# A change to a kernel

A Trainium2 kernel in Tile. Each change is traced through the code before it is run; then its result is given, and at the end why.

## The inputs

From the reference program:

~~~python
D_MODEL = 1024
BATCH = 1
SEQ = 512
DEPTH = 1
MIX_WIDTH = D_MODEL
GMLP_WIDTH = MIX_WIDTH // 2
RWKV_WIDTH = MIX_WIDTH - GMLP_WIDTH
HEAD_DIM = 64
GMLP_HEADS = GMLP_WIDTH // HEAD_DIM
RWKV_HEADS = RWKV_WIDTH // HEAD_DIM
CHUNK = 128
DECAY_LORA = 32
ICLR_LORA = 32
GATE_LORA = 96
RWKV_PROJ = 3 * RWKV_WIDTH + DECAY_LORA + ICLR_LORA + GATE_LORA
IN_WIDTH = 2 * GMLP_WIDTH + RWKV_PROJ
N_GROUPS = 4
EXPERTS_PER_GROUP = 8
N_EXPERTS = N_GROUPS * EXPERTS_PER_GROUP
TOP_K = 2
EXPERT_HIDDEN = 512
MOE_BLOCK = 128
RMS_EPS = 1e-6
LN_EPS = 1e-5
GN_EPS = 64e-5
DEPTH_2 = 2
PLE_DIM = 256
N_EVEN = (DEPTH_2 + 1) // 2
N_ODD = DEPTH_2 // 2
SSD_HEADS = 16
SSD_HEAD_DIM = 64
SSD_INNER = SSD_HEADS * SSD_HEAD_DIM
SSD_GROUPS = 2
SSD_HPG = SSD_HEADS // SSD_GROUPS
SSD_STATE = 128
SSD_CONV = 4
SSD_CHUNK = 128
SSD_XBC = SSD_INNER + 2 * SSD_GROUPS * SSD_STATE
SC_DIM = 1024
SC_CONV = 3
MIX_IN = SSD_INNER + SSD_XBC + SSD_HEADS + 3 * SC_DIM
MIX_OUT = SSD_INNER + SC_DIM
def setup_inputs(seed=0):
    out = dict(first_inputs(seed))
    for name, value in second_inputs(seed + 1).items():
        if name != "x":
            out[name + "_2"] = value
    return out
def setup_inputs(seed=0):
    import zlib
    import numpy as np
    out = dict(_drawn_inputs(seed))
    spreads = {}
    factors = {'ada_b': 4.974,
     'norm1_g': 3.462,
     'gmlp_ln_w': 7.621,
     'gmlp_ln_b': 29.05,
     'gmlp_bs': 3.46,
     'rwkv_w2': 6.962,
     'rwkv_a0': 2.727,
     'rwkv_k_k': 26.138,
     'rwkv_k_a': 5.449,
     'rwkv_gn_w': 27.071,
     'rwkv_gn_b': 46.335,
     'norm2_g': 3.524,
     'router_group_b': 8.0,
     'router_expert_b': 22.628,
     'ssd_conv_b_2': 8.0,
     'ssd_d_2': 4.399,
     'ssd_norm_w_2': 29.595,
     'b_qkv_2': 8.0,
     'attn_sinks_2': 8.0,
     'b_o_2': 5.052,
     'b_ple_gate_2': 8.0}
    for name, (base, spread) in spreads.items():
        noise = np.random.default_rng([zlib.crc32(name.encode()), seed]).standard_normal(out[name].shape)
        drawn = base * np.exp(spread * noise) if base else spread * noise
        out[name] = jnp.asarray(drawn.astype(out[name].dtype))
    for name, factor in factors.items():
        out[name] = (out[name] * factor).astype(out[name].dtype)
    return out
~~~

## The kernel

This version passes the check below. Parts that the changes do not touch are left out, as marked.

~~~python
import math
from contextlib import ExitStack
from itertools import zip_longest
import numpy as np
import concourse.bass as bass
import concourse.tile as tile
from concourse import mybir
F32 = mybir.dt.float32
F32R = mybir.dt.float32r
BF16 = mybir.dt.bfloat16
I32 = mybir.dt.int32
U32 = mybir.dt.uint32
AF = mybir.ActivationFunctionType
OP = mybir.AluOpType
AX = mybir.AxisListType
PSUM = bass.MemoryType.PSUM
T = 512
WT = 1024
D = 1024
DC = D // 128
# ... lines 21 to 38 left out
WIN_GROUPS = [np.arange(_zr + 1536, _zr + 1664), np.arange(_zr + 1568, _zr + 1696)]
for _j in range(4):
    WIN_GROUPS += [np.arange(_zr + o + 128 * _j, _zr + o + 128 * _j + 128) for o in (0, 512, 1024)]
WIN_GROUPS += [np.arange(512 + 256 * _j, 768 + 256 * _j) for _j in range(2)]
WIN_GROUPS += [np.arange(128 * _j, 128 * _j + 128) for _j in range(4)]
# ... lines 44 to 46 left out
def pack_cols(w, groups):
# ... lines 48 to 53 left out
    return np.concatenate(out, axis=1)
CONST = {}
def _const_array(which):
    p = np.arange(128)[:, None]
    q = np.arange(128)[None, :]
    ph, q64 = p % 64, np.arange(64)[None, :]
    row = lambda v: np.broadcast_to(np.asarray(v, np.float32)[None, :], (128, len(v)))
    if which == "c0":
        parts = [("ident", (p == q)), ("ones", np.ones((128, 128))), ("su", (p <= q))]
    elif which == "c1":
        parts = [
            ("bd", (p // 64 == q // 64)),
            ("i64", (ph == q64)),
            ("mu64", (ph < q64)),
            ("mui64", (ph <= q64)),
        ]
        for s in (2, 4, 8, 16, 32):
            parts.append((f"lv{s}", (ph // (2 * s) == q64 // (2 * s)) & (ph % (2 * s) >= s) & (q64 % (2 * s) < s)))
        parts.append(("lv1", ph // 2 == q64 // 2))
        parts.append(("cstart", np.broadcast_to(np.arange(T)[None, :] % 64 != 0, (128, T))))
    elif which == "c2":
# ... lines 75 to 81 stand in the diff
            ("tok", np.arange(4)[None, :] * 128 + p),
        ]
    elif which == "c3":
        j = np.arange(256)[None, :]
        parts = [("band", np.where((j >= p + 1) & (j <= p + 128), 0.0, -1.0e30))]
    n = 0
    for name, a in parts:
        CONST[name] = (which, n, a.shape[1])
        n += a.shape[1]
    return np.concatenate([np.asarray(a, np.float32) for _, a in parts], axis=1)
CONSTS = {n: _const_array(n) for n in ("c0", "c1", "c2", "c3")}
QPERM = np.concatenate([np.arange(64 * h, 64 * h + 64) for c_ in range(2) for i_ in range(4)
                        for h in (8 * c_ + i_, 8 * c_ + 4 + i_)])
def lay_out(inp):
    a = {k: np.asarray(v) for k, v in inp.items()}
    f = {}
    def pv(v):
        return np.asarray(v).reshape(-1, 128).T
    mu = a["rwkv_mu"][0]
    cols = {
# ... lines 102 to 107 left out
        "conv_b": pv(a["ssd_conv_b_2"]), "dskip": pv(np.repeat(a["ssd_d_2"][0], 64)), "ssd_g": pv(a["ssd_norm_w_2"]),
# ... lines 109 to 116 left out
    f["pv"] = np.concatenate([cols[n] for n in PV], axis=1)
# ... lines 118 to 121 left out
    f["wa2"] = np.concatenate([a["rwkv_w2"][0], a["rwkv_a2"][0]], axis=0)
    f["g2"] = a["rwkv_g2"][0]
    f["ln_rows"] = np.concatenate([a["gmlp_ln_w"], a["gmlp_ln_b"]], axis=1)
# ... lines 125 to 127 left out
    f["w_out_a"] = pack_cols(wo[:WOUT_A * 128], [np.arange(m * 128, m * 128 + 128) for m in range(8)])
    f["w_out_b"] = wo[WOUT_A * 128:]
    f["rw"] = np.concatenate([a["router_group_w"][0], a["router_expert_w"][0]], axis=1)
    f["rb"] = np.concatenate([a["router_group_b"], a["router_expert_b"]], axis=1).T
# ... lines 132 to 135 left out
    f["w_mix"] = np.concatenate([wm[:, :2560], wm[:, 2576:]], axis=1)
    f["rows2"] = np.concatenate([a["ssd_dt_bias_2"], a["ssd_a_log_2"], a["attn_sinks_2"], a["b_qkv_2"][:, 1280:]], axis=1)
    f["w_omix"] = a["w_out_mix_2"][0]
    wq = a["w_qkv_2"][0]
    f["w_qkv"] = np.concatenate([wq[:, QPERM], wq[:, 1024:]], axis=1)
# ... lines 141 to 144 left out
    return {k: np.ascontiguousarray(v) for k, v in f.items()}
class Core:
# ... lines 147 to 159 left out
    def c(self, n):
        w, o, m = CONST[n]
        return self.cst[w][:, o:o + m]
# ... lines 163 to 165 left out
    def open_x(self):
        self.xs = ExitStack()
        self.xp = self.xs.enter_context(self.tc.tile_pool(name="xp", bufs=1, side="right", reuse_waits="tile"))
        self.x = self.xp.tile([128, DC, T], F32, name="x")
    def close_x(self):
        self.xs.close()
    def banks(self, **n):
# ... lines 173 to 176 left out
        self.psp = {k: self.psx.enter_context(self.tc.tile_pool(name="ps_" + k, bufs=v, space=PSUM))
                    for k, v in n.items()}
    def weights(self, es, raw, hi, lo):
        self.raw, self.hip, self.lop = ([es.enter_context(self.tc.tile_pool(name=n, bufs=b, reuse_waits="tile"))]
                                        for n, b in (("raw", raw), ("hip", hi), ("lop", lo)))
    def mm(self):
        return self.psp["mm"].tile([128, T], F32, name="mm")
    def aux(self, tag="aux"):
        return self.psp[tag].tile([128, T], F32, name=tag)
# ... lines 186 to 210 left out
    def mm3(self, ps, w, xh, xl, start, stop):
        nc = self.nc
        h, l = w
        nc.tensor.matmul(ps, h, xh, start=start, stop=False)
        nc.tensor.matmul(ps, h, xl, start=False, stop=False)
        nc.tensor.matmul(ps, l, xh, start=False, stop=stop)
    def split(self, src, xh, xl):
        self.nc.scalar.activation(xh, src, AF.Copy)
        self.nc.vector.tensor_tensor(xl, src, xh, op=OP.subtract)
    def linear(self, ws, x, evac, k_outer=False):
        n = ws[0][0].shape[1]
        nm = n // 128
        K = len(ws)
        sl = lambda w, m: (w[0][:, m * 128:(m + 1) * 128], w[1][:, m * 128:(m + 1) * 128])
        if k_outer:
            ps = [self.mm() for _ in range(nm)]
# ... lines 227 to 231 left out
        else:
            for m in range(nm):
                ps = self.mm()
# ... lines 235 to 248 left out
class Weave:
    HOP = 0.15
    def __init__(self):
        self.now, self.done, self.tasks, self.beats, self.free = 0.0, set(), [], [], dict(v=0.0, a=0.0)
    def add(self, name, gen, after=(), pace=None, lead=0.0):
# ... lines 254 to 256 left out
    def then(self, ops):
        at = self.now
        for op in ops.split():
            at = max(at + self.HOP, self.free[op[0]]) + float(op[1:])
            self.free[op[0]] = at
        return at + self.HOP if ops else at
# ... lines 263 to 292 left out
def rms(K, t, xs, out):
    nc, c = K.nc, K.c
    ss = K.aux()
    for k in range(DC):
        sq = t(k % 2)
        nc.scalar.activation(sq, xs[k], AF.Square)
        nc.tensor.matmul(ss, c("ones"), sq, start=(k == 0), stop=(k == DC - 1))
    v = t(2)
    nc.vector.tensor_scalar(v, ss, 1.0 / D, 1e-6, op0=OP.mult, op1=OP.add)
    r = K.rsqrt(v, t(3), t(0))
    for k in range(DC):
        nc.vector.tensor_tensor(out(k), xs[k], r, op=OP.mult)
def modulate(K, xs, gname, mod, sh, sc, out):
    nc = K.nc
    G = K.cp.tile([128, DC], F32, name="nG")
    nc.vector.scalar_tensor_tensor(G, mod[:, sc * 8:sc * 8 + 8], 1.0, K.pv(gname), op0=OP.add, op1=OP.mult)
    for k in range(DC):
# ... lines 310 to 316 left out
def first(K, dbg):
    tc, nc, A = K.tc, K.nc, K.A
    K.banks(mm=2, aux=2, inv=1, ix=1, it=1, seq=1)
# ... lines 320 to 324 left out
    rw = er.enter_context(tc.tile_pool(name="rw", bufs=1))
    rw2 = er.enter_context(tc.tile_pool(name="rw2", bufs=3))
# ... lines 327 to 333 left out
    for h in range(2):
        for i in range(4):
            k = 4 * h + i
            xt = act.tile([128, T], F32, name="xl")
# ... lines 338 to 340 left out
    def ada_rows(c0):
        ps = [K.mm(), K.mm()]
# ... lines 343 to 348 left out
        row = K.wtile(K.lop, F32, "wlo")
        for i in range(2):
            nc.scalar.activation(row[:1, i * 512:(i + 1) * 512], ps[i][:1], AF.Copy)
        pt = K.aux()
        for i in range(8):
            nc.tensor.matmul(pt[:, i:i + 1], row[:1, i * 128:(i + 1) * 128], c("ones")[:1, :1], start=True, stop=True)
        o = c0 // 128
        nc.vector.tensor_tensor(mod[:, o:o + 8], pt[:, :8], pv("ada_b")[:, o:o + 8], op=OP.add)
# ... lines 357 to 365 left out
        ps = K.aux()
# ... lines 367 to 376 left out
    for xn in modulate(K, xin, "norm1_g", mod, 0, 1, lambda k: nt_(k % 2)):
        xh = act.tile([128, T], F32R, name="xh")
        xl = act.tile([128, T], F32R, name="xl")
        K.split(xn, xh, xl)
        h.append((xh, xl))
# ... lines 382 to 412 left out
        nc.scalar.activation(out, ps, AF.Copy, scale=omm[:, col - o:col - o + 1])
# ... lines 414 to 422 left out
    ps = [K.mm(), K.mm()]
# ... lines 424 to 434 left out
    def lin_pair(j):
        for m in range(3):
            ws = take()
            ps = K.mm()
# ... lines 439 to 449 left out
    mb = lambda n, w=8: c(n)[:, None, :].to_broadcast([128, w, 64])
    ST = {}
    def prod(l, r, same=False, bank="aux"):
        ps = K.aux(bank)
# ... lines 454 to 458 left out
        ps = K.aux()
# ... lines 460 to 464 left out
    def rwkv_a(j):
        r, k, v = Z[j, 0], Z[j, 1], Z[j, 2]
        js = slice(j * 128, (j + 1) * 128)
        ps = K.aux()
        nc.tensor.matmul(ps, wa2[:32, js], lx[:32], start=True, stop=True)
        sg = t("sg")
        nc.scalar.activation(sg, ps, AF.Sigmoid, bias=pv("w0", j))
        yield 0.43, "", "a1.85"
        ps = K.aux()
        nc.tensor.matmul(ps, wa2[32:64, js], lx[32:64], start=True, stop=True)
        a = t("a")
        nc.scalar.activation(a, ps, AF.Sigmoid, bias=pv("a0", j))
# ... lines 477 to 484 left out
        nc.vector.tensor_tensor(c8(dm), c8(cs), c8(cs)[:, :, 31:32].to_broadcast([128, 8, 64]), op=OP.subtract)
# ... lines 486 to 488 left out
        ps = K.aux()
# ... lines 490 to 493 left out
        ri = K.rsqrt(sq, t("e1"), bt)
# ... lines 495 to 501 left out
        nc.vector.tensor_tensor(kk, kk, ri, op=OP.mult)
# ... lines 503 to 540 left out
        ps = K.aux()
        nc.tensor.matmul(ps, c("bd"), k2, start=True, stop=True)
        bon = keep("bon")
        nc.vector.tensor_tensor(bon, ps, v, op=OP.mult)
# ... lines 545 to 548 left out
        U, y1 = keep("U"), rw2.tile([128, T], F32, name="q_y1", bufs=4)
        nc.scalar.activation(U, prod(aak, vt), AF.Copy)
        yield 1.28, "", "a0.5"
        nc.scalar.activation(y1, prod(vt, ark), AF.Copy)
        yield 1.28, "", "a0.5"
        ST[j].update(art=art, bon=bon, btt=btt, S=S, arb=arb, U=U, y1=y1, fc=fc)
    def rwkv_inv(j):
# ... lines 556 to 559 left out
        ps = prod(nt, c("i64"), same=True, bank="inv")
# ... lines 561 to 563 left out
        px, pt = K.aux("ix"), K.aux("it")
        for o, i in ((px, X), (pt, XT)):
# ... lines 566 to 571 left out
        for sz in (2, 4, 8, 16, 32):
# ... lines 573 to 580 left out
            grow(pt, P, XT, sz == 32)
            nc.scalar.activation(XT, pt, AF.Copy)
# ... lines 583 to 611 left out
    def rwkv_out(j):
# ... lines 613 to 615 left out
        py = K.aux()
# ... lines 617 to 624 left out
        y = q["y1"]
        nc.vector.tensor_tensor(y, py, y, op=OP.add)
        ps = K.aux()
# ... lines 628 to 632 left out
        ps = K.aux()
        nc.tensor.matmul(ps, c("bd"), sq, start=True, stop=True)
        nc.vector.tensor_scalar(sq, ps, 1.0 / 64, 64e-5, op0=OP.mult, op1=OP.add)
        ri = K.rsqrt(sq, rw.tile([128, T], F32, name="o_ri"))
        yield 0.85, "v0.4 a1.8 v0.6 v0.66 v0.66"
        nc.vector.tensor_tensor(y, y, ri, op=OP.mult)
        nc.vector.tensor_scalar(y, y, pv("gn_w", j), pv("gn_b", j), op0=OP.mult, op1=OP.add)
        nc.vector.tensor_tensor(y, y, q["bon"], op=OP.add)
        ps = K.aux()
        nc.tensor.matmul(ps, g2[:, js], lg, start=True, stop=True)
        nc.vector.tensor_tensor(y, y, ps, op=OP.mult)
    vn = []
    def gmlp_v(q):
        wv = take()
        for b in range(4):
            ps = K.mm()
            bs = slice(b * 128, (b + 1) * 128)
            for k in range(8):
                xh, xl = h[k]
                wh, wl = wv[k]
                nc.tensor.matmul(ps[:, :256], xh[:, bs], wh, start=(k == 0), stop=False)
                nc.tensor.matmul(ps[:, :256], xl[:, bs], wh, start=False, stop=False)
                nc.tensor.matmul(ps[:, :256], xh[:, bs], wl, start=False, stop=(k == 7))
# ... lines 656 to 672 left out
    def gmlp_u():
        lnr = [t("dm"), t("e1")]
        r_ = A["ln_rows"]
        for i in range(2):
            nc.gpsimd.dma_start(lnr[i], bass.AP(tensor=r_.tensor, offset=r_.offset + i * 512, ap=[[0, 128], [1, 512]]))
# ... lines 678 to 681 left out
        for i in range(2):
            w3 = wsT[i].rearrange("p (h t) -> p h t", t=128)
            nc.gpsimd.dma_start(w3, A["gmlp_wsT"][:, 4 * i:4 * i + 4, :])
            nc.vector.tensor_tensor(w3, w3, c("su")[:, None, :].to_broadcast([128, 4, 128]), op=OP.mult)
        bst = t("kt")
        bs_ = A["gmlp_bs"]
        for s in range(2):
            nc.gpsimd.dma_start(bst[s * 64:(s + 1) * 64].rearrange("p (j t) -> p j t", t=128),
                                bass.AP(tensor=bs_.tensor, offset=bs_.offset + s * 128,
                                        ap=[[0, 64], [256, 4], [1, 128]]))
        for m in range(4):
            ws = take()
            ps = K.mm()
# ... lines 695 to 707 left out
            nc.vector.tensor_tensor(g.rearrange("p (b t) -> p b t", b=4), pm.rearrange("p (b t) -> p b t", b=4),
                                    bst[:, None, m * 128:(m + 1) * 128].to_broadcast([128, 4, 128]), op=OP.add)
# ... lines 710 to 714 left out
    def fin(i, y):
        xh = act.tile([128, T], F32R, name="xh")
        xl = act.tile([128, T], F32R, name="xl")
        K.split(y, xh, xl)
        yT[i] = (xh, xl)
    def add_x(m, ps):
        nc.vector.scalar_tensor_tensor(K.x[:, m, :], ps, mod[:, 16 + m:17 + m], K.x[:, m, :], op0=OP.mult, op1=OP.add)
    def out_a():
        for m in range(8):
            ws = take()
            ps = K.mm()
# ... lines 726 to 731 left out
        after = [DENSE[i - 1] for i in [DENSE.index(n)] if i] + dict(L2=["A0"], L3=["A1"], u=["A3"]).get(n, [])
# ... lines 733 to 744 left out
    for k in range(DC):
        nc.sync.dma_start(K.x[:, k, :], A["xT"][128 * k:128 * k + 128, :])
    w.run("O1")
    fin(4, ST[0]["y1"])
    fin(5, ST[1]["y1"])
# ... lines 750 to 752 left out
    fin(6, ST[2]["y1"])
    fin(7, ST[3]["y1"])
    wb = [take()[0], take()[0]]
    K.banks(mm=4, aux=4)
    K.ss = K.aux()
# ... lines 758 to 762 left out
    for m in range(8):
        ps = K.mm()
        ms = slice(m * 128, m * 128 + 128)
        for i in range(2):
            K.mm3(ps, (wb[i][0][:, ms], wb[i][1][:, ms]), *yT[6 + i], start=(i == 0), stop=(i == 1))
        add_x(m, ps)
        if m > 1:
            square()
        sqs.append(rw.tile([128, T], F32, name="o_sq" if m % 2 else "o_ri"))
        nc.scalar.activation(sqs[-1], K.x[:, m, :], AF.Square)
    square()
    square()
    K.mod = mod
    er.close()
    if dbg:
        dbg(K, locals())
    es.close()
DENSE = ["L0", "L1", "L2", "v0", "L3", "v1", "u"]
LEAD = dict(A=2.0, I=0.0, Q=6.0, O=0.0)
# ... lines 782 to 787 stand in the diff
    ET = mybir.EngineType
    K.mid = K.ctx.enter_context(tc.tile_pool(name="mid", bufs=1))
    es = ExitStack()
    K.weights(es, 6, 7, 7)
# ... lines 792 to 798 stand in the diff
    yd = tc.dram_tile([2 * T, D], F32, name="yd")
    rwt = mo.tile([128, DC, 36], F32, name="rwt")
    nc.gpsimd.dma_start(rwt, A["rw"].rearrange("(k p) n -> p k n", p=128))
    rbt = mo.tile([128, 1], F32, name="rbt")
    nc.gpsimd.dma_start(rbt[:36], A["rb"])
    one16, bef16 = mo.tile([128, 128], BF16, name="one16"), mo.tile([128, 128], BF16, name="bef16")
    nc.scalar.activation(one16, c("ones"), AF.Copy)
    nc.scalar.activation(bef16, c("before"), AF.Copy)
    gate0 = A["moe_gate"][0].rearrange("(p k) n -> p k n", p=128)
    def weights(name, e):
        src = A["moe_" + name][e]
        if len(src.shape) == 3:
            src = src.rearrange("o k n -> (o k) n")
        src = src.rearrange("(p k) n -> p k n", p=128)
        kt = WT // src.shape[2]
        hs = []
        for k in range(0, src.shape[1], kt):
            hs += K.prep(src[:, k:k + kt, :], kt, src.shape[2])
# ... lines 817 to 820 left out
    h2 = rt.tile([128, DC, T], F32, name="h2")
    ps_l = K.mm()
    v = rt.tile([128, T], F32, name="n0")
    nc.vector.tensor_scalar(v, K.ss, 1.0 / D, 1e-6, op0=OP.mult, op1=OP.add)
    r = K.rsqrt(v, rt.tile([128, T], F32, name="n1"), rt.tile([128, T], F32, name="n2"))
    G = mo.tile([128, DC], F32, name="nG")
    nc.vector.scalar_tensor_tensor(G, mod[:, 32:40], 1.0, pv("norm2_g"), op0=OP.add, op1=OP.mult)
    for k in range(DC):
# ... lines 829 to 831 left out
        nc.tensor.matmul(ps_l[:36], rwt[:, k, :], hk, start=(k == 0), stop=(k == DC - 1))
    LT = rt.tile([36, T], F32, name="LT")
    nc.scalar.activation(LT, ps_l[:36], AF.Identity, bias=rbt[:36])
    ps_l = K.mm()
    for b in range(4):
        nc.tensor.transpose(ps_l[:, b * 36:(b + 1) * 36], LT[:, b * 128:(b + 1) * 128], c("ident")[:36, :36])
    L = rt.tile([128, 4, 36], F32, name="L")
    nc.vector.tensor_copy(L.rearrange("p b n -> p (b n)"), ps_l[:, :144])
    for b in range(4):
        ht = rt.tile([128, D], F32, name="ht", bufs=2)
        for q in range(2):
            ps = K.aux()
            for i in range(4):
                nc.tensor.transpose(ps[:, i * 128:(i + 1) * 128], h2[:, 4 * q + i, b * 128:(b + 1) * 128], c("ident"))
# ... lines 846 to 851 left out
    V = nc.vector
    io = lambda name, m: c(name)[:, None, :].to_broadcast([128, 4, m])
    bc = lambda a, m: a[:, :, None].to_broadcast([128, 4, m])
    def first_max(x, m, iob):
        mx, eq, mn, oh = sm([4]), sm([4, m]), sm([4]), sm([4, m])
        V.tensor_reduce(mx, x, axis=AX.X, op=OP.max)
        V.tensor_tensor(eq, x, bc(mx, m), op=OP.is_equal)
        V.tensor_tensor(eq, eq, io(iob, m), op=OP.mult)
        V.tensor_reduce(mn, eq, axis=AX.X, op=OP.min)
        V.tensor_tensor(oh, io(iob, m), bc(mn, m), op=OP.is_equal)
# ... lines 862 to 865 left out
    ge, gs, gp = sm([4, 4]), sm([4]), sm([4])
    V.tensor_tensor(ge, gl, bc(gm, 4), op=OP.subtract)
    nc.scalar.activation(ge, ge, AF.Exp)
    V.tensor_reduce(gs, ge, axis=AX.X, op=OP.add)
    V.reciprocal(gp, gs)
    pr, sel = sm([4, 4, 8]), sm([4, 8])
    V.tensor_tensor(pr, el, og[:, :, :, None].to_broadcast([128, 4, 4, 8]), op=OP.mult)
# ... lines 873 to 878 left out
    V.tensor_tensor(e2, m2, m1, op=OP.subtract)
    nc.scalar.activation(e2, e2, AF.Exp)
    V.tensor_scalar(den, e2, 1.0, None, op0=OP.add)
# ... lines 882 to 886 left out
    for i, o in enumerate((o1, o2)):
        V.tensor_tensor(E[i].rearrange("p b (g e) -> p b g e", g=4), og[:, :, :, None].to_broadcast([128, 4, 4, 8]),
                        o[:, :, None, :].to_broadcast([128, 4, 4, 8]), op=OP.mult)
    Es = sm([4, 32], BF16)
    V.tensor_tensor(Es, E[0], E[1], op=OP.add)
# ... lines 892 to 895 left out
    for b in range(4):
        nc.tensor.matmul(rk3[:, b + 1:5, :], one16, Es[:, b:b + 1, :].to_broadcast([128, 4 - b, 32]), start=False,
                         stop=(b == 3), skip_group_check=True)
    ps_c = ps_r[:, 128:160]
    cnt, st, zero32 = sm([32], p=mo), sm([32], p=mo), sm([32])
    V.tensor_copy(cnt, ps_c)
    V.tensor_scalar(zero32, cnt, 0.0, None, op0=OP.mult)
    V.tensor_tensor_scan(st, cnt, zero32, 0.0, op0=OP.add, op1=OP.add)
    V.tensor_tensor(st, st, cnt, op=OP.subtract)
    sti = sm([32], I32, p=mo)
    V.tensor_copy(sti, st)
    rks, tmp, pos = sm([4, 32]), sm([2, 4, 32]), sm([2, 4])
    both = lambda x: x[:, None, :, :].to_broadcast([128, 2, 4, 32])
    V.tensor_tensor(rks, rk3[:, :4, :], st[:, None, :].to_broadcast([128, 4, 32]), op=OP.add)
    V.tensor_tensor(tmp, E2, both(rks), op=OP.mult)
    V.tensor_reduce(pos, tmp, axis=AX.X, op=OP.add)
    posi, pm, pb = sm([2, 4], I32), sm([2, 4], I32), sm([2, 4], I32)
    V.tensor_copy(posi, pos)
    V.tensor_scalar(pm, posi, 127, None, op0=OP.bitwise_and)
    V.tensor_scalar(pb, posi, 7, None, op0=OP.arith_shift_right)
    pmf, pbf = sm([2, 4]), sm([2, 4])
    V.tensor_copy(pmf, pm)
    V.tensor_copy(pbf, pb)
# ... lines 919 to 925 stand in the diff
            V.tensor_scalar(R, c("io128"), pmf[:, i, b:b + 1], None, op0=OP.is_equal)
            nc.tensor.matmul(ps_t[:, :8], R, B[:, b, :], start=(i == 0 and b == 0), stop=(i == 1 and b == 3))
    tki = sm([8], I32)
    V.tensor_copy(tki, ps_t[:, :8])
    rank = sm([2, 4], p=mo)
    V.tensor_tensor(tmp, E2, both(rk3[:, :4, :]), op=OP.mult)
    V.tensor_reduce(rank, tmp, axis=AX.X, op=OP.add)
    yrow = sm([2, 4], p=mo)
    V.tensor_scalar(yrow[:, 0, :], c("tok"), 1.0, None, op0=OP.add)
    V.tensor_scalar(yrow[:, 1, :], c("tok"), float(T + 1), None, op0=OP.add)
    wtk = sm([2, 4], p=mo)
    V.tensor_copy(wtk, wt)
    ps_y = K.aux()
# ... lines 939 to 951 stand in the diff
        V.tensor_copy(w, ps[:, m:2 * m])
        return yi, w
    yi, ws = rows_of(ps_y, 32, lambda _, sh, dt=F32: sm(sh, dt, p=mo))
    for r in raw0:
        wg0 += K.conv(*r)
    V.memset(xsort[:, :, SLOTS:], 0.0)
    x0 = [mo.tile([128, DC, 128], F32R, name=n_) for n_ in ("x0h", "x0l")]
    for s in range(8):
        xg = h2.rearrange("p k t -> p (k t)")[:, s % 4 * D:s % 4 * D + D]
        nc.gpsimd.indirect_dma_start(out=xg, out_offset=None, in_=h2d,
                                     in_offset=bass.IndirectOffsetOnAxis(ap=tki[:, s:s + 1], axis=0))
        xv = xg.rearrange("p (f k) -> p k f", k=8)
        for q in range(2):
            ps = K.aux()
            for i in range(4):
                nc.tensor.transpose(ps[:, i * 128:(i + 1) * 128], xv[:, 4 * q + i, :], c("ident"))
            o = xsort[:, 4 * q:4 * q + 4, s * 128:(s + 1) * 128]
            ps = ps.rearrange("p (k t) -> p k t", k=4)
            if s == 0:
                K.split(ps, x0[0][:, 4 * q:4 * q + 4, :], x0[1][:, 4 * q:4 * q + 4, :])
            (nc.scalar.copy if q else V.tensor_copy)(o, ps)
    K.ple = tc.dram_tile([2, D, T], F32, name="ple")
    for i in range(2):
        p = rt.tile([128, 2, T], F32, name="p")
        nc.sync.dma_start(p, A["pT"][i].rearrange("(k p) t -> p k t", p=128))
        ph, pl = rt.tile([128, 2, T], F32R, name="ph"), rt.tile([128, 2, T], F32R, name="pl")
        K.split(p, ph, pl)
        wp = [K.prep(A["w_ple"][i][k * 128:(k + 1) * 128, None, :], 1, D)[0] for k in range(2)]
        for m in range(8):
            ms = slice(m * 128, m * 128 + 128)
            ps = K.mm()
            for k in range(2):
                K.mm3(ps, (wp[k][0][:, ms], wp[k][1][:, ms]), ph[:, k, :], pl[:, k, :], start=(k == 0), stop=(k == 1))
            o = rt.tile([128, T], F32, name="po", bufs=2)
# ... lines 986 to 994 stand in the diff
    V.tensor_copy(nxi, qe[:, 31:32])
    E32 = [sm([4, 32], p=mo) for _ in range(2)]
    for i in range(2):
        nc.gpsimd.tensor_copy(E32[i], E[i])
    E = E32
    er.close()
    wk = pool(name="wk", bufs=2)
    def lin(ps, xh, xl, ww, n0=0):
        for k in range(len(ww)):
            wh, wl = ww[k]
            wh, wl = wh[:, n0:n0 + 512], wl[:, n0:n0 + 512]
            nc.tensor.matmul(ps, xh[:, k, :], wh, start=(k == 0), stop=False)
            nc.tensor.matmul(ps, xl[:, k, :], wh, start=False, stop=False)
            nc.tensor.matmul(ps, xh[:, k, :], wl, start=False, stop=(k == len(ww) - 1))
    def gated(e, start, wg=None):
# ... lines 1010 to 1021 stand in the diff
        return g
    def turned(g):
# ... lines 1024 to 1039 stand in the diff
                                     in_=y, in_offset=None, bounds_check=2 * T - 1, oob_is_err=False)
    def overflow(total):
# ... lines 1042 to 1072 stand in the diff
        V.tensor_tensor(qt, qt, blk, op=OP.add)
        V.tensor_scalar(blk, blk, 0.5, None, op0=OP.is_gt)
        V.tensor_tensor(qt, qt, blk, op=OP.mult)
        V.tensor_scalar(qt, qt, -1.0, None, op0=OP.add)
# ... lines 1077 to 1088 stand in the diff
                               skip_runtime_bounds_check_because=why)
# ... lines 1090 to 1095 stand in the diff
            down(e, *turned(gated(e, start)), y1, w1)
        eo.close()
    hid = None
    for e in range(32):
        start = None
        if e:
            start = nc.values_load(sti[0:1, e:e + 1], engines=(ET.Activation, ET.DVE), min_val=0, max_val=SLOTS,
                                   skip_runtime_bounds_check_because="the starts are sums of the experts' counts")
        g = gated(e, start, None if e else wg0)
        if e:
# ... lines 1106 to 1113 stand in the diff
    ys = []
    for b in range(4):
        for i in range(2):
            o = (2 * b + i) * D
            ys.append(rooms[:, o:o + D])
            nc.sync.dma_start(ys[-1], yd[i * T + b * 128:i * T + (b + 1) * 128, :])
    ss = K.mm()
    K.r = K.xp.tile([128, T], F32, name="r3")
    for b in range(4):
        y0, y1 = ys[2 * b:2 * b + 2]
        bs = slice(b * 128, (b + 1) * 128)
        V.tensor_tensor(y0, y0, y1, op=OP.add)
        for q in range(2):
            ps = K.aux()
            for i in range(4):
                nc.tensor.transpose(ps[:, i * 128:(i + 1) * 128], y0[:, (4 * q + i) * 128:(4 * q + i + 1) * 128],
                                    c("ident"))
            for i in range(4):
# ... lines 1132 to 1134 left out
            sq = wk.tile([128, 4, 128], F32, name="eg")
# ... lines 1136 to 1138 left out
        v = wk.tile([128, 128], F32, name="cv")
        V.tensor_scalar(v, ss[:, bs], 1.0 / D, 1e-6, op0=OP.mult, op1=OP.add)
# ... lines 1141 to 1143 left out
class LayerNorm:
    def __init__(self, K, t):
        self.K, self.t = K, t
        self.s, self.q = t("s"), t("q")
        self.n = [0, 0]
    def add(self, x, half=None):
# ... lines 1150 to 1162 left out
    def finish(self, half):
        K, nc = self.K, self.K.nc
# ... lines 1165 to 1169 left out
        nc.scalar.activation(m, p1[:, sl], AF.Copy, scale=1.0 / D)
        sq = self.t("sq")[:, sl]
        nc.scalar.activation(sq, p1[:, sl], AF.Square, scale=1.0 / D)
        nc.vector.scalar_tensor_tensor(v, p2[:, sl], 1.0 / D, sq, op0=OP.mult, op1=OP.subtract)
        nc.vector.tensor_scalar(v, v, 0.0, 1e-5, op0=OP.max, op1=OP.add)
        self.m, self.r = m, K.rsqrt(v, self.t("r")[:, sl], sq)
    def apply(self, x, half, g, b, xh, xl):
        nc = self.K.nc
        sl = HALVES[half]
        x, xh, xl = x[:, sl], xh[:, sl], xl[:, sl]
# ... lines 1180 to 1182 left out
        self.K.split(x, xh, xl)
def second(K, out, dbg=None):
    tc, nc, A = K.tc, K.nc, K.A
    c, pv, V = K.c, K.pv, nc.vector
# ... lines 1187 to 1190 left out
    nc.gpsimd.dma_start(rows, bass.AP(tensor=r_.tensor, offset=r_.offset, ap=[[0, 128], [1, 304]]))
    dtb, alog, snk, bv = rows[:, 0:16], rows[:, 16:32], rows[:, 32:48], rows[:, 48:304]
    chunks = lambda: [K.x[:, k, :] for k in range(DC)]
    act = es.enter_context(tc.tile_pool(name="act", bufs=16, reuse_waits="tile"))
    pair = lambda: (act.tile([128, T], F32R, name="xh"), act.tile([128, T], F32R, name="xl"))
# ... lines 1196 to 1199 left out
    for k in range(DC):
        V.scalar_tensor_tensor(xs_[k], xs_[k], pv("final_g", k), K.r, op0=OP.mult, op1=OP.mult)
        xh, xl = pair()
        K.split(xs_[k], xh, xl)
        x3.append((xh, xl))
    xd = tc.dram_tile([D, T], F32, name="xd")
    for k in range(DC):
# ... lines 1207 to 1210 left out
    sp = eb.enter_context(tc.tile_pool(name="ssd", bufs=1, reuse_waits="tile"))
# ... lines 1212 to 1239 left out
    K.split(wdr, wdh, wdl)
    ps = K.mm()
    for k in range(DC):
        ks = slice(k * 16, k * 16 + 16)
        K.mm3(ps[:16], (wdh[:, ks], wdl[:, ks]), *x3[k], start=(k == 0), stop=(k == DC - 1))
    dtT = t1("ar")
    nc.scalar.activation(dtT[:16], ps[:16], AF.Copy)
    ps = K.mm()
    for b in range(4):
        nc.tensor.transpose(ps[:, b * 16:(b + 1) * 16], dtT[:16, b * 128:(b + 1) * 128], c("ident")[:16, :16])
    u = sp.tile([128, 4, 16], F32, name="d_u")
    V.tensor_tensor(u, ps[:, :64].rearrange("p (b h) -> p b h", b=4), dtb[:, None, :].to_broadcast([128, 4, 16]), op=OP.add)
# ... lines 1252 to 1256 left out
    V.tensor_scalar(z, y, 2.0, None, op0=OP.add)
    V.reciprocal(z, z)
    V.tensor_tensor(z, z, y, op=OP.mult)
    V.tensor_tensor(w, z, z, op=OP.mult)
    V.tensor_scalar(y, w, 1.0 / 17, 1.0 / 15, op0=OP.mult, op1=OP.add)
    for i in range(13, 0, -2):
        V.tensor_tensor(y, y, w, op=OP.mult)
        V.tensor_scalar(y, y, 1.0 / i, None, op0=OP.add)
    V.tensor_tensor(y, y, z, op=OP.mult)
    V.tensor_scalar(u, u, 0.0, None, op0=OP.max)
    dt = sm("dt")
    V.scalar_tensor_tensor(dt, y, 2.0, u, op0=OP.mult, op1=OP.add)
# ... lines 1269 to 1271 left out
    V.scalar_tensor_tensor(da, dt, -1.0, na[:, None, :].to_broadcast([128, 4, 16]), op0=OP.mult, op1=OP.mult)
    ps = K.aux()
# ... lines 1274 to 1276 left out
    ps = K.aux()
# ... lines 1278 to 1282 left out
    V.tensor_tensor(dtd, dtd, dt, op=OP.mult)
    ps = K.aux()
# ... lines 1285 to 1292 left out
    def short(i0):
        wb, wc, wh = (group(2560 + o + i0 * 128) for o in (0, 1024, 2048))
        for i in range(2):
# ... lines 1296 to 1309 left out
            xh, xl = pair()
            K.split(o, xh, xl)
            ysc.append((xh, xl))
    state = {}
    def ssd(b, g):
# ... lines 1315 to 1317 left out
        for i in range(4):
            nc.tensor.transpose(px[:, i * 128:(i + 1) * 128], xf[4 * g + i][:, bs], c("ident"))
# ... lines 1320 to 1322 left out
        V.tensor_tensor(h3(xdt), p3, dt[:, b, hs, None].to_broadcast([128, 8, 64]), op=OP.mult)
        ps = K.aux()
# ... lines 1325 to 1327 left out
        row = sp.tile([128, 8, 128], F32, name="s2_row")
        nc.scalar.dma_start(row, bass.AP(tensor=ard.tensor, offset=ard.offset + (b * 16 + g * 8) * 128,
                                         ap=[[0, 128], [128, 8], [1, 128]]))
        M = sp.tile([128, 8, 128], F32, name="s2_M")
        for h in range(8):
            V.tensor_scalar(M[:, h, :], row[:, h, :], acs[:, b, g * 8 + h:g * 8 + h + 1], 0.0,
                            op0=OP.subtract, op1=OP.min)
        nc.scalar.activation(M, M, AF.Exp)
        V.tensor_tensor(M, M, cb[:, None, :].to_broadcast([128, 8, 128]), op=OP.mult)
        if b:
            nc.scalar.activation(row, row, AF.Exp)
            V.tensor_tensor(row, row, Cf[g][:, None, bs].to_broadcast([128, 8, 128]), op=OP.mult)
        py = K.aux()
        for h in range(8):
            o = py[(h % 2) * 64:(h % 2) * 64 + 64, (h // 2) * 128:(h // 2 + 1) * 128]
            nc.tensor.matmul(o, xdt[:, h * 64:(h + 1) * 64], M[:, h, :], start=True, stop=(b == 0))
            if b:
                nc.tensor.matmul(o, state[g][:, h * 64:(h + 1) * 64], row[:, h, :], start=False, stop=True)
        if b < 3:
            xde = t1("xde")
            V.tensor_tensor(h3(xde), p3, dtd[:, b, hs, None].to_broadcast([128, 8, 64]), op=OP.mult)
            ps = K.aux()
            nc.tensor.transpose(ps[:, :128], Bf[g][:, bs], c("ident"))
# ... lines 1351 to 1357 left out
            else:
                V.tensor_tensor(h3(state[g]), h3(state[g]), dec[:, b, hs, None].to_broadcast([128, 8, 64]), op=OP.mult)
# ... lines 1360 to 1369 left out
    for g in range(2):
# ... lines 1371 to 1386 left out
        ps = K.aux()
# ... lines 1388 to 1391 left out
        for m in range(4 * g, 4 * g + 4):
            V.scalar_tensor_tensor(xf[m], xf[m], pv("ssd_g", m), r, op0=OP.mult, op1=OP.mult)
            ysd[m] = pair()
            K.split(xf[m], *ysd[m])
    eb.close()
    K.open_x()
    for k in range(DC):
        nc.scalar.dma_start(K.x[:, k, :], xd[k * 128:(k + 1) * 128, :])
    lp = es.enter_context(tc.tile_pool(name="lp", bufs=1, reuse_waits="tile"))
    lp2 = es.enter_context(tc.tile_pool(name="lp2", bufs=2, reuse_waits="tile"))
    lt = lambda n: lp.tile([128, T], F32, name="l_" + n)
# ... lines 1403 to 1409 left out
        x, ps = K.x[:, m, sl], ps[:, sl]
# ... lines 1411 to 1419 left out
    def residual_norm(wss, ys, m0, ln, g, b, i, scale=ALPHA, bias=None):
        ws = [cols(w, j) for w in wss for j in range(2)]
        xs = [pair() for _ in range(DC)]
        for half, hs in enumerate(HALVES):
            for j, w in enumerate(ws):
                ps = K.mm()
# ... lines 1426 to 1429 left out
            for k in range(DC):
                ln.apply(K.x[:, k, :], half, pv(g, i * 8 + k), pv(b, i * 8 + k), *xs[k])
        return xs
    def linear_halves(ws, xs):
        ps = [K.mm() for _ in ws]
        for hs in HALVES:
            for k in range(DC):
                for p, w in zip(ps, ws):
                    K.mm3(p[:, hs], w[k], xs[k][0][:, hs], xs[k][1][:, hs], start=(k == 0), stop=(k == DC - 1))
        return ps
    def ffn_ple(i, xs, last):
        wg, wu, wd = A["w_ffn_gate"][i], A["w_ffn_up"][i], A["w_ffn_down"][i]
        ln = LayerNorm(K, lt)
        for p0, pn in ((0, 8), (8, 8), (16, 6)):
            hid = []
            for m in range(p0, p0 + pn, 2):
# ... lines 1446 to 1449 left out
                def fin(j):
# ... lines 1451 to 1454 left out
                    K.split(h, *hid[-1])
# ... lines 1456 to 1473 left out
        def ev(m, ps):
# ... lines 1475 to 1483 left out
            else:
                new.append(pair())
                K.split(x, *new[-1])
        for m, ps in enumerate(linear_halves([cols(w, j) for w in (gate(0), gate(1)) for j in range(2)], xs)):
# ... lines 1488 to 1491 left out
    ln = LayerNorm(K, lt)
# ... lines 1493 to 1498 left out
    ap = eq.enter_context(tc.tile_pool(name="at", bufs=1, reuse_waits="tile"))
    ap2 = eq.enter_context(tc.tile_pool(name="at2", bufs=2, reuse_waits="tile"))
    K.const("c3", ap)
    K.banks(mm=2, sc=2, pt=2, po=2)
    q = ap.tile([128, DC, T], F32, name="q")
# ... lines 1504 to 1508 left out
    for b in range(4):
        ps = K.mm()
        bs = slice(b * 128, (b + 1) * 128)
        for k in range(DC):
            xh, xl = xs[k]
            wh, wl = wv[k]
            nc.tensor.matmul(ps[:, :256], xh[:, bs], wh, start=(k == 0), stop=False)
            nc.tensor.matmul(ps[:, :256], xh[:, bs], wl, start=False, stop=False)
            nc.tensor.matmul(ps[:, :256], xl[:, bs], wh, start=False, stop=(k == DC - 1))
        V.tensor_tensor(vv[:, b, :], ps[:, :256], bv, op=OP.add)
    band = c("band")
    def attend(kc, b):
# ... lines 1521 to 1525 left out
        for s in range(2):
            hs = slice(s * 64, s * 64 + 64)
            for i0 in (0, 2):
# ... lines 1529 to 1539 left out
                nm, es_, sm_ = (ap2.tile([128, 2], F32, name=n_) for n_ in ("pn", "pe", "ps"))
# ... lines 1541 to 1550 left out
                pt = K.aux("pt")
                for i in range(2):
                    for kb in range(nb):
                        o = (i * 2 + kb) * 128
                        nc.tensor.transpose(pt[:, o:o + 128], P[:, i, kb * 128:(kb + 1) * 128], c("ident"))
                PT = lt2("h")
                if nb == 2:
                    nc.scalar.activation(PT, pt, AF.Copy)
                else:
                    v2 = lambda t: t.rearrange("p (i k q) -> p i k q", i=2, k=2)[:, :, 0, :]
                    nc.scalar.activation(v2(PT), v2(pt), AF.Copy)
# ... lines 1562 to 1574 left out
    def attended(kc):
        for b in range(4):
            attend(kc, b)
        for m in range(4 * kc, 4 * kc + 4):
            os_.append(pair())
            K.split(q[:, m, :], *os_[-1])
# ... lines 1581 to 1586 left out
    K.banks(mm=4, aux=4)
    ln = LayerNorm(K, lt)
# ... lines 1589 to 1594 left out
def model(tc, A, out):
    with ExitStack() as ctx:
        K = Core(tc, ctx, A)
        first(K, None)
        moe(K, None)
        second(K, out)
def kernel(**inputs):
# ... lines 1602 to 1608 left out
    out = nc.dram_tensor("out_0_dram", (D, T), F32, kind="ExternalOutput").ap()
# ... lines 1610 to 1612 left out
    return np.ascontiguousarray(np.asarray(r.results[0]["out_0_dram"]).T)[None]
~~~

## The check

Each version is built for the chip and then run in the instruction-level simulator with its race detector on. The run must end, and the outputs must be finite and agree with the reference within bounds. A version can fail by a data race, a semaphore race, a deadlock, NaN or inf, wrong values, a read of memory that it has not written, or a refusal by the build. The simulator fills memory that was never written with NaN and refuses most reads of bytes that still belong to an earlier tile. Tile gives a tile its slot at its first write; tiles of one tag take their slots in the order in which the code first writes them, while other ready work may be reordered; a deadlock over slots is found when the kernel is built.

## Change 1, to the kernel above

~~~diff
--- before.py
+++ after.py
@@ -75,7 +75,7 @@
         parts = [
             ("before", (p < q)),
             ("io128", row(np.arange(128))),
-            ("io8", row(np.arange(8))),
+            ("io16", row(np.arange(16))),
             ("io32", row(np.arange(32))),
             ("io4b", row(np.arange(4) - 4)),
             ("io8b", row(np.arange(8) - 8)),
@@ -782,6 +782,8 @@
 PACE = dict(L0=0.64, L1=2.0, L2=1.6, v0=2.0, L3=2.0, v1=1.6, u=1.4, out=0.8)
 BIG = 1.0e6
 SLOTS = 2 * T
+BLK = 96
+MORE = 10
 def moe(K, dbg):
     tc, nc, A = K.tc, K.nc, K.A
     c, pv, mod = K.c, K.pv, K.mod
@@ -792,7 +794,7 @@
     pool = lambda **k: es.enter_context(tc.tile_pool(reuse_waits="tile", **k))
     mo = pool(name="mo", bufs=1)
     mo2 = pool(name="mo2", bufs=2)
-    xsort = mo.tile([128, DC, SLOTS + 128], F32, name="xsort")
+    xsort = mo.tile([128, DC, SLOTS + BLK], F32, name="xsort")
     K.const("c2", mo)
     wg0 = []
     h2d = tc.dram_tile([T, D], F32, name="h2d")
@@ -919,7 +921,7 @@
     ps_t = K.aux()
     for i in range(2):
         B = sm([4, 8])
-        V.tensor_tensor(B, io("io8", 8), bc(pbf[:, i, :], 8), op=OP.is_equal)
+        V.tensor_tensor(B, c("io16")[:, None, :8].to_broadcast([128, 4, 8]), bc(pbf[:, i, :], 8), op=OP.is_equal)
         V.tensor_tensor(B, B, bc(c("tok"), 8), op=OP.mult)
         for b in range(4):
             R = rt.tile([128, 128], F32, name="R", bufs=3)
@@ -939,13 +941,14 @@
     for i in range(2):
         for b in range(4):
             R = rt.tile([128, 128], F32, name="R", bufs=3)
-            V.tensor_scalar(R, c("io128"), rank[:, i, b:b + 1], None, op0=OP.is_equal)
+            V.tensor_scalar(R[:, :BLK], c("io128")[:, :BLK], rank[:, i, b:b + 1], None, op0=OP.is_equal)
             B = rt.tile([128, 64], F32, name="B2", bufs=3)
             V.tensor_scalar(B[:, :32], E[i][:, b, :], yrow[:, i, b:b + 1], None, op0=OP.mult)
             V.tensor_scalar(B[:, 32:], E[i][:, b, :], wt[:, i, b:b + 1], None, op0=OP.mult)
-            nc.tensor.matmul(ps_y[:, :64], R, B, start=(i == 0 and b == 0), stop=(i == 1 and b == 3))
+            nc.tensor.matmul(ps_y[:BLK, :64], R[:, :BLK], B, start=(i == 0 and b == 0), stop=(i == 1 and b == 3))
     def rows_of(ps, m, mk):
         f, yi, w = mk("f", [m]), mk("yi", [m], I32), mk("w", [m])
+        f, yi, w, ps = f[:BLK], yi[:BLK], w[:BLK], ps[:BLK]
         V.tensor_scalar(f, ps[:, :m], 0.5, BIG, op0=OP.is_lt, op1=OP.mult)
         V.tensor_tensor(f, f, ps[:, :m], op=OP.add)
         V.tensor_scalar(yi, f, -1.0, None, op0=OP.add)
@@ -986,9 +989,9 @@
             nc.scalar.activation(o, ps, AF.Copy)
             nc.sync.dma_start(K.ple[i, ms, :], o)
     nx, qe, qs = sm([32], p=mo), sm([32], p=mo), sm([32], p=mo)
-    V.tensor_scalar(nx, cnt, 128.5, None, op0=OP.is_gt)
-    for lim in (256.5, 384.5):
-        V.scalar_tensor_tensor(nx, cnt, lim, nx, op0=OP.is_gt, op1=OP.add)
+    V.tensor_scalar(nx, cnt, BLK + 0.5, None, op0=OP.is_gt)
+    for lim in range(2 * BLK, T, BLK):
+        V.scalar_tensor_tensor(nx, cnt, lim + 0.5, nx, op0=OP.is_gt, op1=OP.add)
     V.tensor_tensor_scan(qe, nx, zero32, 0.0, op0=OP.add, op1=OP.add)
     V.tensor_tensor(qs, qe, nx, op=OP.subtract)
     nxi = sm([1], I32, p=mo)
@@ -1010,12 +1013,12 @@
         if start is None:
             xh, xl = x0
         else:
-            xh = wk.tile([128, DC, 128], F32R, name="exh")
-            xl = wk.tile([128, DC, 128], F32R, name="exl")
-            K.split(xsort[:, :, bass.ds(start, 128)], xh, xl)
-        pg, pu = K.mm(), K.mm()
+            xh = wk.tile([128, DC, BLK], F32R, name="exh")
+            xl = wk.tile([128, DC, BLK], F32R, name="exl")
+            K.split(xsort[:, :, bass.ds(start, BLK)], xh, xl)
+        pg, pu = K.mm()[:BLK], K.mm()[:BLK]
         lin(pg, xh, xl, wg or weights("gate", e))
-        g = wk.tile([128, 512], F32, name="eg")
+        g = wk.tile([BLK, 512], F32, name="eg")
         nc.scalar.activation(g, pg, AF.Silu)
         lin(pu, xh, xl, weights("up", e))
         V.tensor_tensor(g, g, pu, op=OP.mult)
@@ -1024,16 +1027,16 @@
         gv = g.rearrange("p (f k) -> p k f", k=4)
         pt = K.aux()
         for k in range(4):
-            nc.tensor.transpose(pt[:, k * 128:(k + 1) * 128], gv[:, k, :], c("ident"))
-        hh = wk.tile([128, 4, 128], F32R, name="ehh")
-        hl = wk.tile([128, 4, 128], F32R, name="ehl")
-        K.split(pt.rearrange("p (k t) -> p k t", k=4), hh, hl)
+            nc.tensor.transpose(pt[:, k * BLK:(k + 1) * BLK], gv[:, k, :], c("ident")[:BLK, :BLK])
+        hh = wk.tile([128, 4, BLK], F32R, name="ehh")
+        hl = wk.tile([128, 4, BLK], F32R, name="ehl")
+        K.split(pt[:, :4 * BLK].rearrange("p (k t) -> p k t", k=4), hh, hl)
         return hh, hl
     def down(e, hh, hl, yi, w):
         wd = weights("down", e)
-        y = wk.tile([128, D], F32, name="ey")
+        y = wk.tile([BLK, D], F32, name="ey")
         for q in range(2):
-            pd = K.aux()
+            pd = K.aux()[:BLK]
             lin(pd, hh, hl, wd, q * 512)
             nc.scalar.activation(y[:, q * 512:(q + 1) * 512], pd, AF.Copy, scale=w)
         nc.gpsimd.indirect_dma_start(out=yd, out_offset=bass.IndirectOffsetOnAxis(ap=yi, axis=0),
@@ -1042,31 +1045,29 @@
         eo = ExitStack()
         ov = eo.enter_context(tc.tile_pool(name="ov", bufs=1))
         om = lambda n, shape, dt=F32: ov.tile([128] + shape, dt, name="o_" + n)
-        ge, lt_, t8 = om("ge", [8, 32]), om("lt", [8, 32]), om("t8", [8, 32])
-        q3 = c("io8")[:, :, None].to_broadcast([128, 8, 32])
-        b3 = lambda t: t[:, None, :].to_broadcast([128, 8, 32])
+        ge, lt_, t8 = om("ge", [16, 32]), om("lt", [16, 32]), om("t8", [16, 32])
+        q3 = c("io16")[:, :, None].to_broadcast([128, 16, 32])
+        b3 = lambda t: t[:, None, :].to_broadcast([128, 16, 32])
         V.tensor_tensor(ge, q3, b3(qe), op=OP.is_ge)
-        eqf, stf = om("eqf", [8]), om("stf", [8])
+        eqf, stf = om("eqf", [16]), om("stf", [16])
         V.tensor_reduce(eqf, ge, axis=AX.X, op=OP.add)
         V.tensor_scalar(eqf, eqf, 31.0, None, op0=OP.min)
         V.tensor_tensor(lt_, q3, b3(qs), op=OP.is_ge)
         V.tensor_tensor(ge, lt_, ge, op=OP.subtract)
         V.tensor_tensor(t8, q3, b3(qs), op=OP.subtract)
-        V.tensor_scalar(t8, t8, 1.0, 128.0, op0=OP.add, op1=OP.mult)
+        V.tensor_scalar(t8, t8, 1.0, float(BLK), op0=OP.add, op1=OP.mult)
         V.tensor_tensor(t8, t8, b3(st), op=OP.add)
         V.tensor_tensor(t8, t8, ge, op=OP.mult)
         V.tensor_reduce(stf, t8, axis=AX.X, op=OP.add)
-        eqi, sqi = om("eqi", [8], I32), om("sqi", [8], I32)
+        eqi, sqi = om("eqi", [16], I32), om("sqi", [16], I32)
         V.tensor_copy(eqi, eqf)
         V.tensor_copy(sqi, stf)
         qt, pl_ = om("qt", [2, 4]), om("pl", [2, 4])
-        ri, rj = om("ri", [2, 4], I32), om("rj", [2, 4], I32)
-        V.tensor_copy(ri, rank)
-        V.tensor_scalar(rj, ri, 127, None, op0=OP.bitwise_and)
-        V.tensor_copy(pl_, rj)
-        V.tensor_scalar(rj, ri, 7, None, op0=OP.arith_shift_right)
         blk, tmp = om("blk", [2, 4]), om("tmp", [4, 32])
-        V.tensor_copy(blk, rj)
+        V.tensor_scalar(blk, rank, BLK - 0.5, None, op0=OP.is_gt)
+        for lim in range(2 * BLK, T, BLK):
+            V.scalar_tensor_tensor(blk, rank, lim - 0.5, blk, op0=OP.is_gt, op1=OP.add)
+        V.scalar_tensor_tensor(pl_, blk, -float(BLK), rank, op0=OP.mult, op1=OP.add)
         for i in range(2):
             V.tensor_tensor(tmp, E[i], qs[:, None, :].to_broadcast([128, 4, 32]), op=OP.mult)
             V.tensor_reduce(qt[:, i, :], tmp, axis=AX.X, op=OP.add)
@@ -1077,12 +1078,12 @@
         ps = K.aux()
         for i in range(2):
             for b in range(4):
-                R, B = om("R", [128]), om("B", [16])
-                V.tensor_scalar(R, c("io128"), pl_[:, i, b:b + 1], None, op0=OP.is_equal)
-                V.tensor_scalar(B[:, :8], c("io8"), qt[:, i, b:b + 1], yrow[:, i, b:b + 1], op0=OP.is_equal, op1=OP.mult)
-                V.tensor_scalar(B[:, 8:], c("io8"), qt[:, i, b:b + 1], wtk[:, i, b:b + 1], op0=OP.is_equal, op1=OP.mult)
-                nc.tensor.matmul(ps[:, :16], R, B, start=(i == 0 and b == 0), stop=(i == 1 and b == 3))
-        yq, wq = rows_of(ps, 8, om)
+                R, B = om("R", [BLK]), om("B", [32])
+                V.tensor_scalar(R, c("io128")[:, :BLK], pl_[:, i, b:b + 1], None, op0=OP.is_equal)
+                V.tensor_scalar(B[:, :16], c("io16"), qt[:, i, b:b + 1], yrow[:, i, b:b + 1], op0=OP.is_equal, op1=OP.mult)
+                V.tensor_scalar(B[:, 16:], c("io16"), qt[:, i, b:b + 1], wtk[:, i, b:b + 1], op0=OP.is_equal, op1=OP.mult)
+                nc.tensor.matmul(ps[:BLK, :32], R, B, start=(i == 0 and b == 0), stop=(i == 1 and b == 3))
+        yq, wq = rows_of(ps, 16, om)
         with tc.For_i(0, total, 1) as q:
             why = "blocks and experts are counted on the chip"
             e = nc.values_load(eqi[0:1, bass.ds(q, 1)], engines=(ET.SP,), min_val=0, max_val=31,
@@ -1090,6 +1091,7 @@
             start = nc.values_load(sqi[0:1, bass.ds(q, 1)], engines=(ET.Activation, ET.DVE), min_val=0, max_val=SLOTS,
                                    skip_runtime_bounds_check_because=why)
             y1, w1 = om("y1", [1], I32), om("w1", [1])
+            y1, w1 = y1[:BLK], w1[:BLK]
             V.tensor_copy(y1, yq[:, bass.ds(q, 1)])
             V.tensor_copy(w1, wq[:, bass.ds(q, 1)])
             e = bass.ds(e, 1)
@@ -1106,8 +1108,8 @@
             down(e - 1, *hid, yi[:, e - 1:e], ws[:, e - 1:e])
         hid = turned(g)
     down(31, *hid, yi[:, 31:], ws[:, 31:])
-    total = nc.values_load(nxi[0:1, 0:1], min_val=0, max_val=7,
-                           skip_runtime_bounds_check_because="at most 7 blocks of 128 lie beyond the experts' first")
+    total = nc.values_load(nxi[0:1, 0:1], min_val=0, max_val=MORE,
+                           skip_runtime_bounds_check_because="no more blocks lie beyond the experts' first")
     with tc.If(total > 0):
         overflow(total)
     rooms = xsort.rearrange("p k s -> p (k s)")
~~~

### Trace

1. The hunks, in order.
 - Constant `io8` becomes `io16`, so `c2` grows by 8 columns.
 - `BLK = 96` and `MORE = 10` are added.
 - `xsort` shrinks from 1152 to 1120 slots.
 - The token lookup reads `c("io16")[:, None, :8]`.
 - The first-block row table uses `R[:, :BLK]` and PSUM rows `ps_y[:BLK, :64]`, and `rows_of` cuts all its tiles to 96 partitions.
 - The count thresholds for `nx` go to multiples of 96.
 - `gated` uses `exh`, `exl` of 96 columns, `pg`, `pu` cut to 96 partitions, and `eg` of 96 partitions.
 - `turned` transposes 96 rows with `c("ident")[:BLK, :BLK]` into four 96-column pieces.
 - `down` uses `ey` and `pd` of 96 partitions.
 - `overflow` widens its 8-entry tables to 16 and derives `blk`, `pl_` from comparisons. It cuts `R`, the matmul output, `y1` and `w1` to 96.
 - `total` has a maximum of `MORE`.

2. `io16` lookup. `B = sm([4, 8])` is written from a [128, 4, 8] broadcast of the first 8 of 16 columns, values 0 to 7, the same numbers `io8` held. `pbf` is `posi >> 7`, positions 0 to 1023, so 0 to 7. The sort positions still use 128 for the gather of `xsort`, and the gather loop `for s in range(8)` still writes 8 × 128 = 1024 slots. The two block sizes do not have to agree there, because experts read `xsort` by start slot.

3. Bounds of `xsort`. Is 96 slots of padding enough? A start may be as large as 1024, for an expert after all tokens; 1024 + 96 = 1120 is the tile width. `V.memset(xsort[:, :, SLOTS:], 0.0)` writes exactly the 96 extra slots. An overflow block starts at `st + 96*(k+1)`, which is below the expert's end and so below 1024. Every read slot has been written, so no NaN comes from here.

4. `nx`. The first test is count > 96.5, then `range(192, 512, 96)` gives 192, 288, 384, 480, each plus 0.5. A count of 96 gives 0 and 97 gives 1; 192 gives 1 and 193 gives 2; 512 gives 5, since ceil(512/96) = 6. Counts sum to 1024. An expert with k extra blocks holds at least 96k + 1 tokens, so 11 extras would need more than 1056, and 10 is the ceiling. It is reachable by two experts of 512. `MORE = 10` and 16 table columns cover it.

5. First-block table. `rank` of 0 to 95 matches one column of `c("io128")[:, :BLK]`; a rank of 96 or more matches none and contributes zero. The matmul has stationary `R[:, :BLK]` of 96 columns, moving `B` of 64, and output `ps_y[:BLK, :64]`: 96 × 64, consistent. In `rows_of`, `f`, `yi`, `w` and `ps` are all cut to 96 before the first write. An empty row gets BIG − 1, above `bounds_check=2 * T - 1`, and is dropped. No unwritten partition is read by the later `yi[:, e - 1:e]`, as the returned view has 96 partitions.

6. The expert loop, first trip, e = 0. `start = None`, and the call is `gated(0, None, wg0)`. The branch taken is `xh, xl = x0`. What is the shape of `x0`? The line is `x0 = [mo.tile([128, DC, 128], F32R, name=n_) for n_ in ("x0h", "x0l")]`, which the diff does not alter. It is filled by `K.split(ps, x0[0][:, 4 * q:4 * q + 4, :], ...)` with 128 tokens. So the stationary tile holds 128 columns per k.

7. Where do those columns go? `pg, pu = K.mm()[:BLK], K.mm()[:BLK]` gives outputs of [96, 512]. `lin(pg, xh, xl, ...)` runs `nc.tensor.matmul(ps, xh[:, k, :], wh, start=(k == 0), stop=False)`. The slice `xh[:, k, :]` takes the whole last dimension, 128 for `x0`. The product `lhsT.T @ rhs` is thus [128, 512], while the output operand is [96, 512]. By the Trainium skill's account of TensorE, a matmul computes `lhsT.T @ rhs`, so the stationary column count must be the output's partition count. Could some printed line cut `x0` to 96? `gated` assigns `x0` unsliced, `lin` is unchanged, and no later rebinding of `x0` stands in the shown lines. The shapes disagree by 32 rows on the first expert's matmul, and again for `pu`.

8. Middle trip, e = 1. `exh` is [128, 8, 96], the source is `xsort[:, :, bass.ds(start, BLK)]` of 96, and the output is 96 × 512: consistent. Last trip, e = 31, the same. The mismatch belongs to e = 0 alone, which has its own preloaded tile.

9. `turned`. `gv[:, k, :]` is 96 partitions × 128, the identity 96 × 96, the output `pt[:, k*96:(k+1)*96]` 128 × 96; four pieces fill 384 of 512 columns, 1536 bytes, in one bank. The split reads `pt[:, :4 * BLK]`, only written columns. In `down`, the stationary `hh[:, k, :]` has 96 columns, `pd` 96 partitions, `y` 96 partitions, and `w` is [96, 1].

10. `overflow`. `blk` counts `rank` above 95.5, 191.5, 287.5, 383.5, 479.5; rank 200 gives 2, and `pl_ = 200 − 192 = 8`. Rank 511 gives 5 and 31. `pl_` is taken before `blk` is turned into a flag at `V.tensor_scalar(blk, blk, 0.5, None, op0=OP.is_gt)`. The queue index is (`qs` + `blk`) × flag − 1, so block 1 lands on `qs`. A start is `(q − qs + 1) * 96 + st`, consistent. The matmul is 96 × 32, and `rows_of(ps, 16, om)` splits it at 16. `io8` has no surviving use in the printed lines.

11. Space. `ge`, `lt`, `t8` grow by 1 KiB each per partition, and the small tables by far less; `xsort` gives back 1 KiB and the four 96-wide `wk` tags give back more across two buffers. Growth is small.

12. Weighing. The block arithmetic, padding, queue and row tables hold together. The one fault is the operand pair at e = 0: a 128-column stationary `x0` against a 96-partition output. It does not depend on schedule or data and is met while instructions are being built, before simulation. A builder that checks matmul shapes should refuse it. The remaining chance of passing is that such a pair is accepted and the 32 extra rows do no harm. The forecast is a refusal by the build.

Verdict before the run: the build refuses it (chance of passing: 7 in 100).

### Result

The version was refused by the build.

~~~text
AssertionError: matmul output partition dimension mismatch: expected 128 (lhsT free dimension), but got 96
  line 1601, in model: moe(K, None)
  line 1106, in moe: g = gated(e, start, None if e else wg0)
  line 1020, in gated: lin(pg, xh, xl, wg or weights("gate", e))
  line 1009, in lin: nc.tensor.matmul(ps, xh[:, k, :], wh, start=(k == 0), stop=False)
~~~

## Trying a fix

Steps 6 and 7 found this fault: the message's 128 is the column count of `xh[:, k, :]` taken from the uncut `x0`, and its 96 is the partition count of `pg`. Cutting both halves of `x0` to `BLK` in `gated` repairs both `pg` and `pu`.

~~~diff
--- before.py
+++ after.py
@@ -1012,5 +1012,5 @@
     def gated(e, start, wg=None):
         if start is None:
-            xh, xl = x0
+            xh, xl = (x_[:, :, :BLK] for x_ in x0)
         else:
             xh = wk.tile([128, DC, BLK], F32R, name="exh")
~~~

The first expert's stationary pieces now have 96 columns, as `pg` and `pu` have 96 partitions. Slots 0 to 95 of `x0` are written by the split, and ranks of 96 or more go to the overflow blocks. No tile grows. What remains is a second fault that the early refusal hid, in the dynamic loop, the 96-row indirect store or the pool that `overflow` opens. The traced shapes and bounds agree, so a pass is expected. Chance of passing: 88 in 100.

The patched version passed the check.

The pass confirms that cutting `x0` to `BLK` in `gated` closes the fault; it does not show which `overflow` blocks the inputs exercised, and the patched version was not run on a chip. The patch cures the fault for the check and adds no order. It keeps `x0` 128 columns wide, so 2 KiB per partition over both halves is written and never read by a matmul. The other place to mend is the allocation of `x0` together with its split.

## Why change 1 failed

The rule is that the stationary operand's column count is the output's partition count. It follows from the product `lhsT.T @ rhs`, given on the Trainium skill's TensorE page; that the build asserts it comes from the message. In the passing kernel the same `x0` met `K.mm()` uncut, and the later experts' tiles were equally wide, so the two counts agreed on every trip.

On a chip. The build refuses this version, so no program exists and nothing reaches a chip.

The trace in hindsight. The forecast was right. Steps 6 and 7 decided it, and both hold. The counts recount: 1024 + 96 = 1120 slots, five extra blocks for 512 tokens, at most 10 extra blocks in all, 1536 bytes in `turned`.

Step 12 left open whether the builder accepts such a pair; the message settles that it does not. The patched version's pass agrees with the forecasts of steps 2 to 5 and 8 to 11 for the check. Which of the `overflow` paths its inputs exercised is not shown, so whether the extreme counts of step 4 and ranks of step 10 were run is not known.

To carry over. When a change alters a block size, list every tile that can reach the shared matmul, the preloaded one of the first trip included, and compare its column count with the output's partitions. Where such a tile is itself made narrower, look also at the line that fills it.
